# A change to a kernel

A Trainium2 kernel in raw Bass. Each change is traced through the code before it is run; then its result is given, and at the end why.

## The inputs

From the reference program:

~~~python
D_MODEL = 1024
BATCH = 1
SEQ = 512
DEPTH = 2
GRID_W = 64
CTX_LEN = 256
HEAD_DIM = 64
NA_HEADS = 4
NA_WIN_R = 8
NA_WIN_C = 16
NA_QCB = 16
NA_BAND = 32
FNET_GROUPS = 4
FNET_GROUP_DIM = 64
SWA_HEADS = 4
SWA_KV_HEADS = 2
SWA_WINDOW = 128
SWA_BLOCK = 128
HGRN_HEADS = 4
HGRN_DK = 64
HGRN_DV = 64
HGRN_CHUNK = 64
ROPE_THETA = 10000.0
EPS = 1e-6
W_A = NA_HEADS * HEAD_DIM
W_B = FNET_GROUPS * FNET_GROUP_DIM
W_C = SWA_HEADS * HEAD_DIM
W_C_KV = SWA_KV_HEADS * HEAD_DIM
W_DK = HGRN_HEADS * HGRN_DK
W_DV = HGRN_HEADS * HGRN_DV
D_MIX = W_A + W_B + W_C + W_DV
IN_SPLITS = (W_A, W_A, W_A, W_B, W_C, W_C_KV, W_C_KV, W_DK, W_DK, W_DK, W_DV, W_DV)
D_IN = sum(IN_SPLITS)
D_FF = -(-8 * D_MODEL // (3 * 256)) * 256
kernel_name = "hybrid_natten_fnet_swa_hgrn2_dit"
F32 = jnp.float32
_drawn_inputs = setup_inputs
def setup_inputs(seed: int = 0) -> dict:
    key = jax.random.key(seed)
    ks = jax.random.split(key, 20)
    nrm = lambda k, shape, s: jax.random.normal(k, shape, F32) * s
    return {
        'x': nrm(ks[0], (BATCH, SEQ, D_MODEL), 1.0),
        'c': nrm(ks[1], (BATCH, D_MODEL), 1.0),
        'ctx': nrm(ks[2], (BATCH, CTX_LEN, D_MODEL), 1.0),
        'c_ctx': nrm(ks[3], (D_MODEL,), 1.0),
        'w_ada': nrm(ks[4], (DEPTH, D_MODEL, 6 * D_MODEL), 0.5 * D_MODEL ** -0.5),
        'b_ada': nrm(ks[5], (DEPTH, 6 * D_MODEL), 0.02),
        'g_pre_mix': 1.0 + nrm(ks[6], (DEPTH, D_MODEL), 0.1),
        'g_post_mix': 1.0 + nrm(ks[7], (DEPTH, D_MODEL), 0.1),
        'g_pre_ffn': 1.0 + nrm(ks[8], (DEPTH, D_MODEL), 0.1),
        'g_post_ffn': 1.0 + nrm(ks[9], (DEPTH, D_MODEL), 0.1),
        'w_in': nrm(ks[10], (DEPTH, D_MODEL, D_IN), D_MODEL ** -0.5),
        'w_out': nrm(ks[11], (DEPTH, D_MIX, D_MODEL), D_MIX ** -0.5),
        'na_rpb': nrm(ks[12], (DEPTH, NA_HEADS, 2 * NA_WIN_R - 1, 2 * NA_WIN_C - 1), 0.2),
        'w_fnet': nrm(ks[13], (DEPTH, W_B, W_B), W_B ** -0.5),
        'swa_sink': nrm(ks[14], (DEPTH, SWA_HEADS), 1.0),
        'hgrn_lb_logits': nrm(ks[15], (2, DEPTH, W_DK), 1.0),
        'hgrn_norm_g': 1.0 + nrm(ks[16], (DEPTH, W_DV), 0.1),
        'w_ffn_in': nrm(ks[17], (DEPTH, D_MODEL, 2 * D_FF), D_MODEL ** -0.5),
        'w_ffn_out': nrm(ks[18], (DEPTH, D_FF, D_MODEL), D_FF ** -0.5),
    }
def setup_inputs(seed=0):
    import zlib
    import numpy as np
    out = dict(_drawn_inputs(seed))
    spreads = {}
    factors = {'na_rpb': 8.0, 'swa_sink': 8.0, 'hgrn_lb_logits': 3.341}
    for name, (base, spread) in spreads.items():
        noise = np.random.default_rng([zlib.crc32(name.encode()), seed]).standard_normal(out[name].shape)
        drawn = base * np.exp(spread * noise) if base else spread * noise
        out[name] = __import__('jax').numpy.asarray(drawn.astype(out[name].dtype))
    for name, factor in factors.items():
        out[name] = (out[name] * factor).astype(out[name].dtype)
    return out
~~~

## The kernel

This version passes the check below. Parts that the changes do not touch are left out, as marked.

~~~python
from contextlib import ExitStack
import numpy as np
import concourse.bass as bass
from concourse import mybir
from concourse.alu_op_type import AluOpType as ALU
ACT = mybir.ActivationFunctionType
AX_X = mybir.AxisListType.X
F32 = mybir.dt.float32
F32R = mybir.dt.float32r
U8 = mybir.dt.uint8
P = 128
D = 1024
NC = D // P
LAT, CTX = 512, 256
TOK = LAT + CTX
DEPTH = 2
DFF = 2816
GRID_W, ROWS = 64, LAT // 64
HD = 64
EPS = 1e-6
NEG = -1e30
SCALE = HD ** -0.5
KA, VA, KS, VS, FF, FB, IV, QA, UB, QS, QD, GD = 0, 2, 4, 5, 6, 8, 10, 12, 14, 16, 18, 20
N_PROJ, N_PROJ_CTX = 22, 12
ADA_ORDER = tuple(range(12)) + tuple(range(16, 40)) + tuple(range(12, 16))
PROJ_ORDER = (tuple(range(FF, QA)) + tuple(range(QD, N_PROJ)) + tuple(range(FF)) + tuple(range(QS, QD))
              + tuple(range(QA, QS)))
N_ALONE = 8
FFN_CHUNKS = (8, 8, 6)
RING = 3
N_OUT = NC
SH1, SC1, GT1, SH2, SC2, GT2 = (NC * i for i in range(6))
N_ADA = 6 * NC
ADA_FIRST = (SC1 + NC) // 2
G_PRE_MIX, G_POST_MIX, G_PRE_FFN, G_POST_FFN = range(4)
RPB_W = 64
RPB_PAD = 16
BAND = 32
BAND0 = (0, 8, 24, 32)
LEVELS = 7
ROOT_TABLES = "natural_log_exp_and_others"
KEYS = 640
STREAMS = ((0, LAT, 0), (LAT, TOK, 1))
HALF = TOK // 2
def tile_counts(layer):
    g = layer * 49
    at = {"proj": g}
    g += N_PROJ // 2
    at["wout"] = g
    g += N_OUT // 2
    for p, kc in enumerate(FFN_CHUNKS):
        at["in", p] = g
        g += kc
        at["out", p] = g
        g += N_OUT // 2
    at["end"] = g
    return at
N_PAIRS = tile_counts(DEPTH - 1)["end"]
N_TILES = 2 * N_PAIRS
def block_width(l, blk):
    return TOK if l < DEPTH - 1 or blk < N_PROJ_CTX else LAT
STEP_AT = (0, 7, 10, 14, 16, 19) + tuple(19 + 3 * n for n in range(1, 13)) + \
    (57, 58, 60, 61, 63, 64, 66, 67, 70, 72, 75, 77) + (80, 84, 86, 88, 90, 93, 96)
N_STEPS = len(STEP_AT)
def steps_after(l):
    w = [block_width(l, blk) for blk in PROJ_ORDER[N_ALONE:]]
    total, past, given = NC * sum(w), 0, 0
    table = [[0] * NC for _ in PROJ_ORDER]
    for b, width in enumerate(w):
        for k in range(NC):
            past += width
            while given < N_STEPS and STEP_AT[given] * total < 100 * past:
                table[N_ALONE + b][k] += 1
                given += 1
    assert given == N_STEPS
    return table
def backwards(ap):
    dims = [list(d) for d in ap.ap]
    step, n = dims[-1]
    return bass.AP(ap.tensor, ap.offset + step * (n - 1), dims[:-1] + [[-step, n]])
def pieces(T):
    return ((0, HALF, 0), (HALF, TOK, 512)) if T == TOK else ((0, LAT, 0),)
def product_of(bank, T):
    return bank[:].rearrange("p (b t) -> p b t", b=2)[:, :, 0:HALF] if T == TOK else bank[:, 0:LAT]
def as_product(row, T):
    return row.rearrange("p (b t) -> p b t", b=2) if T == TOK else row
def attention_plan(kind, layer):
    return [(True, t) for t in range(4)] + ([(False, t) for t in range(2)] if layer < DEPTH - 1 else [])
def hybrid_kernel(nc, xT, cvec, wstream, adaT, badaT, gT, rpb, wf, sink, lbT, hgT, dftL, dftC, dftD, rotm,
                  rope, swamask, namask, lvmask, sqc, out):
    with ExitStack() as ctx:
        def sem(name):
            return ctx.enter_context(nc.semaphore(name))
        top = [(nc.sbuf_base + 63) // 64 * 64]
        ctx.enter_context(nc.sbuf_tensor("arena", [P, 212_600], U8))
        def region(nbytes):
            top[0] += nbytes
            return top[0] - nbytes
        def at(name, shape, dt, base, off=0):
            return nc.alloc_sbuf_tensor_at(name, shape, dt, offset=base + off)
        CH = TOK * 4
# ... lines 102 to 109 left out
        u_at = r_big
# ... lines 111 to 124 left out
        def small(name, shape, dt=F32):
            n = int(np.prod(shape[1:])) * (4 if dt == F32 else 1)
            small_top[0] += (n + 31) // 32 * 32
            assert small_top[0] <= 5700
            return at(name, shape, dt, r_sm, small_top[0] - (n + 31) // 32 * 32)
# ... lines 130 to 138 left out
        col_gg = small("col_gg", [P, NC, 2])
        eps_c = small("eps_c", [P, 1])
        sinks = small("sinks", [P, DEPTH, 4])
        sink8 = small("sink8", [P, DEPTH, 4])
        lbc = small("lbc", [P, 2, DEPTH, 2])
        lb = small("lb", [P, 2, 2])
        lb1 = small("lb1", [P, 2, 2])
        lbt = small("lbt", [P, 2, 2, 2])
        hgain = small("hgain", [P, DEPTH, 2])
        mx = small("mx", [P, 2, 2])
        nb = small("nb", [P, 3, 2])
        sums = small("sums", [P, 3, 2])
        rinv = small("rinv", [P, 3, 2])
        hmask = small("hmask", [P, LEVELS - 1, HD], U8)
        ident64 = small("ident64", [P, HD])
        fn_l = at("fn_l", [P, 4, 2, LAT], F32, u_at, FF * CH)
        fn_d = at("fn_d", [P, 2 * P], F32, u_at, FF * CH + 16384)
        fn_c = at("fn_c", [P, 2, 2, CTX], F32, u_at, QD * CH)
        fn_w = at("fn_w", [P, 2, 2 * P], F32, u_at, QD * CH + 4096)
        fn_ab = at("fn_ab", [P, 6, 4 * P], F32, u_at, KA * CH)
        fn_f = at("fn_f", [P, 2, TOK], F32, u_at, KS * CH)
        s_sb = at("s_sb", [P, 3, 2, 656], F32, r_h)
        pt_sb = at("pt_sb", [P, 2, 2 * KEYS], F32, r_h, 15744)
        na_b = at("na_b", [P, 9, 256], F32, u_at, FF * CH + 8704)
        na_v = at("na_v", [P, 2, 2, 256], F32, r_f, 2 * CH + 2048)
        na_r = at("na_r", [P, 2, 1024], F32, u_at, FF * CH)
        na_m = at("na_m", [P, 4, BAND], F32, u_at, FF * CH + 8192)
        na_q = at("na_q", [P, 2, 2, P], F32, r_f, 4 * CH)
        na_vs = at("na_vs", [P, 2, 2, 256], F32, r_f, 4 * CH + 2048)
        na_vc = at("na_vc", [P, 2, 256], F32, r_f, 2 * CH)
        sw_m = at("sw_m", [P, 3, 640], F32, r_h, 25984)
        sw_t_l = [at(f"sw_t{l}", [P, 2, LAT], F32, (r_x, r_cb)[l]) for l in range(DEPTH)]
        sw_v_l = [at(f"sw_v{l}", [P, 6, P], F32, (r_x, r_cb)[l], 4096) for l in range(DEPTH)]
        sw_cs = at("sw_cs", [P, 2, LAT], F32, u_at, QD * CH + 6144)
        sw_r = at("sw_r", [P, P], F32, u_at, QD * CH + 10240)
        def pair(name, shape, *homes):
            return [[at(f"{name}{l}{p}", shape(l), F32, *homes[l](p)) for p in range(2)] for l in range(DEPTH)]
# ... lines 176 to 189 left out
        psum = ctx.enter_context(nc.psum_tensor("psum", [P, 4096], F32))
        ps = [psum[:, 1024 * i:1024 * i + 1024] for i in range(4)]
# ... lines 192 to 202 left out
        x_ld = [sem(f"x_loaded{k}") for k in range(2)]
        s_in, s_cin, s_cb = sem("inputs_loaded"), sem("c_loaded"), sem("c_activated")
        s_out = sem("output_stored")
        consts_done = sem("small_consts_done")
        dve_chain, act_chain, pool_chain = sem("dve_chain"), sem("act_chain"), sem("pool_chain")
        sq_sum = sem("squares_summed")
        ada_0_ld = [sem(f"ada_first_loaded{k}") for k in range(ADA_FIRST)]
        ada_0_done = sem("ada_first_done")
        sq_ready, sq_used = sem("squares_ready"), sem("squares_used")
        rstd_ready = sem("rstd_ready")
        scaled = sem("scaled_ready")
        hhi_ready, hlo_ready = sem("h_hi_ready"), sem("h_lo_ready")
        x_upd, pn_m = sem("x_updated"), sem("post_norm_scaled")
        mix_done = sem("mixer_done")
        fn_ld, fn_a, fn_abe = sem("fnet_loaded"), sem("fnet_channels"), sem("fnet_channels_copied")
        fn_t, fn_te, fn_o = sem("fnet_tokens"), sem("fnet_tokens_copied"), sem("fnet_out")
        at_ld, rope_ld = sem("swa_masks_loaded"), sem("rope_tables_loaded")
        na_ld = [sem(f"na_bias_loaded{u}") for u in range(2)]
        na_mask = sem("na_mask_loaded")
        na_bias, na_st = sem("na_bias_ready"), sem("na_block_staged")
        at_pre, at_pre_c = sem("attention_v_transposed"), sem("attention_v_copied")
        rope_p, rope_d = sem("rope_rotated"), sem("rope_done")
        at_s, at_m, at_n, at_p = sem("scores"), sem("score_max"), sem("score_max_negated"), sem("probs")
        at_r, at_k = sem("prob_sums_inverted"), sem("sink_column_restored")
        at_t, at_tc, at_pv = sem("probs_transposed"), sem("probs_t_copied"), sem("pv_done")
        at_q, at_o = sem("probs_scaled"), sem("attention_out_copied")
        nv_t, nv_c = sem("na_v_transposed"), sem("na_v_copied")
        hg_ld, hg_gate, hg_mc = sem("hgrn_masks_loaded"), sem("hgrn_gates"), sem("hgrn_masks_converted")
        hg_f = sem("hgrn_gates_bounded")
        def by_pair(name):
            return [sem(f"{name}{p}") for p in range(2)]
# ... lines 234 to 242 left out
        TP = [tile_counts(l) for l in range(DEPTH)]
        full = [l < DEPTH - 1 for l in range(DEPTH)]
        width = [TOK if f else LAT for f in full]
        MIXERS = 3
        MIX_ORDER = (6, 7, 0, 1, 4, 5, 2, 3)
# ... lines 248 to 254 left out
        def attention_tiles(l):
            return [(kind,) + t for kind in ("na", "swa") for t in attention_plan(kind, l)]
        def heads(kind, r):
            if kind == "na":
                return [(2 * r + j, QA + r, r, j) for j in range(2)]
            return [(2 * j + (r ^ j), QS + (r ^ j), j, r ^ j) for j in range(2)]
        def local_keys(kind):
            return 384 if kind == "swa" else 256
        def key_count(kind, lat, i):
            return local_keys(kind) * lat + CTX
        def score_columns(s, kind, lat, i):
            if kind == "na":
                return [1024 * (s % 2) + 512 * j + 256 - 256 * lat for j in range(2)]
            if lat:
                return [1024 * j + 128 for j in range(2)]
            return [1024 * j + 512 * (s % 2) for j in range(2)]
        def totals(l, p, i, off):
            if i == 0:
                return u_t[:, FF + p, 0:1], 2 * TOK
            return ha_l[l][p][:, 0, off:off + 1], TOK
        def facing(rows, m, blocks):
            step, n = rows.ap[1]
            return bass.AP(rows.tensor, rows.offset, [list(rows.ap[0]), [step + m, 2], [2 * m, blocks], [1, m]])
        def decay_across(l, p, i, off, blocks, back):
            a, rows = totals(l, p, i, off)
            m = 1 << i
            if back:
                return bass.AP(a.tensor, a.offset + rows + 1, [list(a.ap[0]), [-rows - 1, 2], [2, blocks], [0, m]])
            return bass.AP(a.tensor, a.offset + 1, [list(a.ap[0]), [rows - 1, 2], [2, blocks], [0, m]])
        LEVEL_AT = [0, 0] + [TOK - (TOK >> i) for i in range(1, LEVELS)]
        def tile_source(k):
            for l in range(DEPTH):
                b = k - 2 * TP[l]["proj"]
                if 0 <= b < N_PROJ:
                    return k - b + PROJ_ORDER[b]
            return k
        STEPS = [steps_after(l) for l in range(DEPTH)]
        def first_units(k):
            return ada_0[0][:, 2 * k:2 * k + 2] if k < 6 else ada_0[1][:, 2 * k - 12:2 * k - 10]
        @block.sync
        def _(sp):
# ... lines 296 to 304 left out
            def stream(k0, k1):
                for k in range(k0, k1):
                    sp.wait_ge(blk_done, k - RING + 1)
                    sp.dma_start(raw[:, k % RING], wstream[tile_source(k)]).then_inc(raw_ld[k % RING], 16)
            def bias_table(l, cb):
                if cb >= 2:
                    sp.wait_ge(na_bias, 4 * l + cb - 1)
                for rq in range(ROWS):
                    off = (l * 15 + 7 - rq) * 4 * RPB_W + BAND0[cb] - 16 * cb + RPB_PAD
                    src = bass.AP(rpb.tensor, off, [[1, 16], [RPB_W, 4 * ROWS], [1, BAND]])
                    dst = na_r[16 * rq:16 * rq + 16, cb % 2].rearrange("p (n c) -> p n c", c=BAND)
                    sp.dma_start(dst, src).then_inc(na_ld[cb % 2], 16)
            def attention_tables(l):
                sp.wait_ge(mix_done, MIXERS * l + 1)
                sp.dma_start(sw_r[:], rotm).then_inc(rope_ld, 16)
                sp.dma_start(sw_cs[:], rope).then_inc(rope_ld, 16)
                sp.dma_start(na_m[:], namask).then_inc(na_mask, 16)
                for cb in range(2):
                    bias_table(l, cb)
# ... lines 324 to 343 left out
        def _(pool):
            def ada_loads(p0, n):
                for q in range(p0, p0 + n):
                    for u in range(2):
                        pool.wait_ge(ada_done, 4 * q + (2 * u - 1))
                        pool.dma_start(ada_w[:, u], adaT[2 * ADA_ORDER[q] + (2 * ADA_FIRST + u)]).then_inc(ada_ld[u], 16)
            chain = [0]
            def link(ins):
                chain[0] += 1
                ins.then_inc(pool_chain, 1)
                pool.wait_ge(pool_chain, chain[0])
            def squares(g0, b0, n, T):
                for b in range(b0, min(b0 + n, N_OUT - 1)):
                    pool.wait_ge(bank_free[b % 2], g0 + b // 2 + 2)
                    f = f_t[:, b, 0:T]
                    link(pool.tensor_tensor(sq[:, 1 if b == 0 else 0, 0:T], f, f, ALU.mult))
                    if b:
                        link(pool.tensor_tensor(sq[:, 1, 0:T], sq[:, 1, 0:T], sq[:, 0, 0:T], ALU.add))
                    if b == N_OUT - 2:
                        pool.sem_inc(sq_sum, 1)
# ... lines 364 to 375 left out
            for l in range(DEPTH):
                if l == 0:
                    ada_loads(1, 8)
                def stage(cb):
# ... lines 380 to 386 left out
                    for r in range(2):
                        q = u_t[:, QA + r, 0:LAT].rearrange("p (r c) -> p r c", c=GRID_W)
                        ins = pool.tensor_copy(na_q[:, cb % 2, r].rearrange("p (r c) -> p r c", c=16),
                                               backwards(q[:, :, 16 * cb:16 * cb + 16]))
                    ins.then_inc(na_st, 1)
                pool.wait_ge(mix_done, MIXERS * l + 1)
                for k in range(2):
                    pool.wait_ge(bank_free[k], TP[l]["proj"] + PROJ_ORDER.index(QA + k) // 2 + 2)
                for cb in range(4):
                    stage(cb)
                pool.dma_start(fn_c[:], dftC).then_inc(fn_ld, 16)
                pool.dma_start(fn_w[:], wf[l]).then_inc(fn_ld, 16)
                pool.wait_ge(at_m, 2 * unit0["swa", l])
                pool.dma_start(fn_d[:], dftD).then_inc(fn_ld, 16)
                pool.dma_start(fn_l[:], dftL).then_inc(fn_ld, 16)
                if l == 0:
                    pool.wait_ge(mix_done, 2)
# ... lines 404 to 417 left out
        def _(act):
            chain = [0]
            def link(ins):
                chain[0] += 1
                ins.then_inc(act_chain, 1)
                act.wait_ge(act_chain, chain[0])
            def split_hi(k):
                if k < N_TILES:
                    act.wait_ge(raw_ld[k % RING], 16 * (k // RING + 1))
                    act.activation(w_hi[:, k % RING].rearrange("p c n -> p (c n)"), raw[:, k % RING], ACT.Copy)\
                       .then_inc(w_hi_done, 1)
            def copy_phase(g0, n, dst, b0, T):
                for b in range(2 * n):
                    k = 2 * g0 + b
                    split_hi(k + 2)
                    act.wait_ge(blk_done, k + 1)
                    act.activation(as_product(dst[:, b0 + b, 0:T], T), product_of(ps[b % 2], T), ACT.Copy)\
                       .then_inc(bank_free[b % 2], 1)
            def project(l, b):
                blk = PROJ_ORDER[b]
                T = block_width(l, blk)
                act.wait_ge(blk_done, 2 * TP[l]["proj"] + b + 1)
                act.activation(as_product(u_t[:, blk, 0:T], T), product_of(ps[b % 2], T),
                               ACT.Silu if blk >= QD else ACT.Copy).then_inc(bank_free[b % 2], 1)
            def projections(l):
                g0 = 2 * TP[l]["proj"]
# ... lines 444 to 458 left out
            def recurrence(l):
                T = width[l]
                hk, hs, hd, hkt, hms = hk_l[l], hs_l[l], hd_l[l], hkt_l[l], hms_l[l]
                def stage_keys(i, p):
                    m = 1 << i
                    if i:
                        act.wait_ge(hg_u[p], 7 * l + i)
                        act.wait_ge(hg_a[p], 8 * l + i + 1)
                    else:
                        act.wait_ge(hg_gate, 2 * l + p + 1)
                        if l:
                            act.wait_ge(hg_f, 2 * p + 2)
                    act.activation(hs[p][:, 0:T].rearrange("p (n two m) -> p two n m", two=2, m=m),
                                   facing(hk[p][:], m, T // (2 * m)), ACT.Copy).then_inc(hg_s[p], 1)
                for p in range(2):
                    for d in range(2):
                        fz = u_t[:, (FF, FB)[d] + p, :]
                        link(act.activation(hk[p][:, d], fz, ACT.Sigmoid, scale=-1.0))
                        ins = act.activation(fz, fz, ACT.Sigmoid)
                    ins.then_inc(hg_gate, 1)
                    if l == 0:
                        stage_keys(0, p)
# ... lines 481 to 500 left out
                for d in (1, 0):
                    for p in range(2):
                        act.wait_ge(hg_kt[p], 2 * l + 2 - d)
                        act.activation(hkt[p][:, d], ps[2 + p][:, 0:TOK], ACT.Copy).then_inc(hg_ktc[p], 1)
                        yield
                    for p in range(2):
# ... lines 507 to 520 left out
            def splits_only(g0, n):
                for b in range(2 * n):
                    split_hi(2 * g0 + b + 2)
            def ffn_in(g0, n, T):
                for i in range(n):
                    k = 2 * (g0 + i)
                    split_hi(k + 2)
                    act.wait_ge(blk_done, k + 1)
                    act.wait_ge(bank_free[1], i + (g0 + 1))
                    act.activation(as_product(tmp[:, 0, 0:T], T), product_of(ps[0], T), ACT.Silu)\
                       .then_inc(bank_free[0], 1)
                    split_hi(k + 3)
                    act.wait_ge(bank_free[1], i + (g0 + 2))
                    act.activation(hid_hi[:, i, 0:T], tmp[:, 1, 0:T], ACT.Copy).then_inc(hid_hi_done, 1)
            nsq, nn = [0], [0]
            def mean_square(src, T, ready):
                for c in range(NC):
                    ready(c)
                    if nsq[0] >= 2:
                        act.wait_ge(sq_used, nsq[0] - 1)
                    act.activation(sq[:, c % 2, 0:T], src[:, c, 0:T], ACT.Square).then_inc(sq_ready, 1)
                    nsq[0] += 1
                inverse_root(T)
            def inverse_root(T):
                act.wait_ge(sq_used, nsq[0])
                link(act.activation(lnms[:, 0:T], ps[2][:, 0:T], ACT.Ln, bias=eps_c[:, 0:1], scale=1.0 / D))
                act.activation(rstd[:, 0:T], lnms[:, 0:T], ACT.Exp, scale=-0.5).then_inc(rstd_ready, 1)
            def late_mean_square(T):
                act.activation(lnms[:, 0:T], f_t[:, NC - 1, 0:T], ACT.Square).then_inc(sq_ready, 1)
                nsq[0] += 1
                inverse_root(T)
            def pre_norm(T, ready):
                mean_square(x, T, ready)
                for c in range(NC):
                    for lo, hi, v in STREAMS[:2 if T == TOK else 1]:
                        act.wait_ge(scaled, nn[0] + 1)
                        nn[0] += 1
                        act.activation(h_hi[:, c, lo:hi], tmp[:, c % 2, lo:hi], ACT.Identity,
                                       bias=col_sh[:, c, v:v + 1]).then_inc(hhi_ready, 1)
            def attention(l):
# ... lines 561 to 564 left out
                for s in range(U + 2):
                    if s >= 2:
# ... lines 567 to 569 left out
                        if u0 + v >= 2:
                            act.wait_ge(at_pv, u0 + v - 1)
                        act.activation(pt_sb[:, v % 2, 0:2 * n], pt_ps[:, 0:2 * n], ACT.Copy).then_inc(at_tc, 1)
                    if s < U:
                        n = key_count(*tiles[s // 2])
# ... lines 575 to 588 left out
            for u in range(2):
                act.wait_ge(raw_ld[u], 16)
                act.activation(w_hi[:, u].rearrange("p c n -> p (c n)"), raw[:, u], ACT.Copy).then_inc(w_hi_done, 1)
            for l in range(DEPTH):
                tp, T = TP[l], width[l]
                if l == 0:
                    act.wait_ge(s_in, 16 * 6)
                    act.wait_ge(consts_done, 1)
                    pre_norm(TOK, lambda c: act.wait_ge(x_ld[2 * c // NC], 16))
                    act.wait_ge(consts_done, 2)
                    act.activation(lbt[:], lbt[:], ACT.Exp).then_inc(consts_done, 1)
                else:
                    pre_norm(TOK, lambda c: act.wait_ge(x_upd, 2 * l * NC - NC + c + 1))
                projections(l)
                attention(l)
                for j in range(T // P):
                    act.wait_ge(fn_a, sum(width[:l]) // P + j + 1)
                    act.activation(fn_ab[:, j], ps[j % 2][:, 0:512], ACT.Copy).then_inc(fn_abe, 1)
                for n, c in enumerate(MIX_ORDER):
                    act.wait_ge(mix_done, MIXERS * l + (2 if n < NC - 2 else 3))
                    act.activation(h_hi[:, c, 0:T], f_t[:, c, 0:T], ACT.Copy).then_inc(hhi_ready, 1)
                copy_phase(tp["wout"], N_OUT // 2, f_t, 0, T)
                act.wait_ge(bank_free[0], tp["wout"] + N_OUT // 2 + 1)
                act.wait_ge(bank_free[1], tp["wout"] + N_OUT // 2 + 1)
                late_mean_square(T)
                pre_norm(T, lambda c: act.wait_ge(x_upd, 2 * l * NC + c + 1))
                for p, kc in enumerate(FFN_CHUNKS):
                    ffn_in(tp["in", p], kc, T)
                    if p == len(FFN_CHUNKS) - 1:
                        act.preload_act_table_set(ROOT_TABLES)
                    if p == 0:
                        copy_phase(tp["out", p], N_OUT // 2, f_t, 0, T)
                    else:
                        splits_only(tp["out", p], N_OUT // 2)
# ... lines 623 to 626 left out
        def _(pe):
            def passes(tile, k, rhs_hi, rhs_lo, T, begin, end):
                u, slot = tile % 2, tile % RING
                for w, r, first, last in ((w_hi, rhs_hi, begin, False), (w_hi, rhs_lo, False, False),
                                          (w_lo, rhs_hi, False, end)):
                    for lo, hi, at in pieces(T):
                        mm = pe.matmul(ps[u][:, at:at + hi - lo], w[:, slot, k], r[:, k, lo:hi], start=first, stop=last)
                return mm
            def side_by_side(g0, rhs_hi, rhs_lo, kc, T, ready, order):
                for u in range(2):
                    pe.wait_ge(w_lo_done, 2 * g0 + u + 1)
                    pe.wait_ge(bank_free[u], g0 + 1)
                for n, k in enumerate(order):
                    ready(n)
                    for u in range(2):
                        mm = passes(2 * g0 + u, k, rhs_hi, rhs_lo, T, n == 0, n == kc - 1)
                        if n == kc - 1:
                            mm.then_inc(blk_done, 1)
            def product_phase(g0, n, rhs_hi, rhs_lo, kc, T, ready=None, order=range(NC)):
                if ready:
                    side_by_side(g0, rhs_hi, rhs_lo, kc, T, ready, order[:kc])
                for b in range(2 if ready else 0, 2 * n):
                    pe.wait_ge(w_lo_done, 2 * g0 + b + 1)
                    pe.wait_ge(bank_free[b % 2], b // 2 + (g0 + 1))
                    for k in range(kc):
                        mm = passes(2 * g0 + b, k, rhs_hi, rhs_lo, T, k == 0, k == kc - 1)
                    mm.then_inc(blk_done, 1)
# ... lines 654 to 667 left out
            def mean_square(T):
                for c in range(NC):
                    pe.wait_ge(sq_ready, nsq[0] + 1)
                    for lo, hi, _ in STREAMS[:2 if T == TOK else 1]:
                        mm = pe.matmul(ps[2][:, lo:hi], ones, sq[:, c % 2, lo:hi], start=c == 0, stop=c == NC - 1)
                    mm.then_inc(sq_used, 1)
                    nsq[0] += 1
            late = [0]
            def late_mean_square(T):
                late[0] += 1
                for j, (ready, count, src) in enumerate(((sq_sum, late[0], sq[:, 1]), (sq_ready, nsq[0] + 1, lnms))):
                    pe.wait_ge(ready, count)
                    for lo, hi, _ in STREAMS[:2 if T == TOK else 1]:
                        mm = pe.matmul(ps[2][:, lo:hi], ones, src[:, lo:hi], start=j == 0, stop=j == 1)
                mm.then_inc(sq_used, 1)
                nsq[0] += 1
            def fourier(l):
                T = width[l]
                pe.wait_ge(fn_ld, 64 * (l + 1))
                done = sum(width[:l]) // P
                for j in range(T // P):
                    if j >= 2:
                        pe.wait_ge(fn_abe, done + j - 1)
                    for b in range(2):
                        mm = pe.matmul(ps[j % 2][:, 256 * b:256 * b + 256], u_t[:, UB + b, P * j:P * j + P],
                                       fn_d[:], start=True, stop=True)
                    mm.then_inc(fn_a, 1)
                pe.wait_ge(fn_abe, done + T // P)
                for b in range(2):
                    for lo, hi, m, tab in ((0, LAT, 4, fn_l), (LAT, TOK, 2, fn_c))[:2 if T == TOK else 1]:
                        for j in range(m):
                            for part in range(2):
                                mm = pe.matmul(ps[b][:, lo:hi],
                                               fn_ab[:, lo // P + j, 256 * b + P * part:256 * b + P * part + P],
                                               tab[:, j, part], start=j + part == 0, stop=j == m - 1 and part == 1)
                    mm.then_inc(fn_t, 1)
                pe.wait_ge(fn_te, 2 * (l + 1))
                for n in range(2):
                    for lo, hi, _ in STREAMS[:2 if T == TOK else 1]:
                        for b in range(2):
                            mm = pe.matmul(ps[2 + n][:, lo:hi], fn_w[:, b, P * n:P * n + P], fn_f[:, b, lo:hi],
                                           start=b == 0, stop=b == 1)
                    mm.then_inc(fn_o, 1)
            def band_v(l, i):
                pe.wait_ge(na_st, 4 * l + i + 1)
                pe.wait_ge(nv_c, 5 * l + i + 1)
                for j in range(2):
                    for p in range(2):
                        mm = pe.transpose(ps_v[:, j, P * p:P * p + P], na_vs[:, i % 2, p, P * j:P * j + P], ident)
                mm.then_inc(nv_t, 1)
            def attention_prepared(l):
# ... lines 719 to 740 left out
            def attention(l):
                tiles = attention_tiles(l)
                u0, t0 = unit0["na", l], tile0["na", l]
                U = 2 * len(tiles)
                def scores(s):
                    kind, lat, i = tiles[s // 2]
                    L = local_keys(kind)
# ... lines 748 to 771 left out
                def transposes(v):
                    n = key_count(*tiles[v // 2])
                    if u0 + v >= 1:
                        pe.wait_ge(at_tc, u0 + v)
                    for j in range(2):
                        pe.wait_ge(at_q, 2 * (u0 + v) + j + 1)
                        for c in range(n // P):
                            o = KEYS - n + P * c
                            mm = pe.transpose(pt_ps[:, n * j + P * c:n * j + P * c + P], s_sb[:, v % 3, j, o:o + P], ident)
                    mm.then_inc(at_t, 1)
# ... lines 782 to 828 left out
            def recurrence(l):
                T = width[l]
# ... lines 831 to 900 left out
            def chunks_split(parts):
                base = hh[0]
                hh[0] += NC * parts
                return lambda k: pe.wait_ge(hlo_ready, base + (k + 1) * parts)
# ... lines 905 to 925 left out
        def _(dve):
            chain = [0]
            def link(ins):
                chain[0] += 1
                ins.then_inc(dve_chain, 1)
                dve.wait_ge(dve_chain, chain[0])
            def split_lo(k):
                if k < N_TILES:
                    dve.wait_ge(w_hi_done, k + 1)
                    dve.tensor_tensor(w_lo[:, k % RING].rearrange("p c n -> p (c n)"), raw[:, k % RING],
                                      w_hi[:, k % RING].rearrange("p c n -> p (c n)").bitcast(F32), ALU.subtract)\
                       .then_inc(w_lo_done, 1)
            def ada_pair(q):
                l, ql = (ADA_ORDER[q] + ADA_FIRST) // (N_ADA // 2), (ADA_ORDER[q] + ADA_FIRST) % (N_ADA // 2)
                dve.wait_ge(ada_copied, q + 1)
                for u in range(2):
                    dve.wait_ge(ada_ld[u], 16 * q + 16)
                    for v in range(2):
                        dve.wait_ge(ada_done, 4 * q + (2 * u + v + 1))
                        dve.tensor_tensor_reduce(ps[3][:], ada_w[:, u], c_b[:, v], 1.0, 0.0, ALU.mult, ALU.add,
                                                 ada_t[:, u, v:v + 1]).then_inc(ada_done, 1)
                dve.wait_ge(ada_done, 4 * q + 5)
                dst = ada_c[l][:].rearrange("p n v -> p (n v)")[:, 4 * ql:4 * ql + 4]
                dve.tensor_copy(dst, ada_t[:].rearrange("p u v -> p (u v)")).then_inc(ada_copied, 1)
            def lo_phase(g0, n, ada=(0, 0), add=False, T=TOK):
                for i in range(n):
                    for u in range(2):
                        k = 2 * (g0 + i) + u
                        split_lo(k + 2)
                        if add:
                            dve.wait_ge(blk_done, k + 1)
                            dst = f_t[:, 2 * i + u, 0:T]
                            dve.tensor_tensor(as_product(dst, T), as_product(dst, T), product_of(ps[u], T), ALU.add)\
                               .then_inc(bank_free[u], 1)
                    if i < ada[1]:
                        ada_pair(i + ada[0])
            def ffn_in(g0, q0, n, T, ada):
                for i in range(n):
# ... lines 964 to 973 left out
                    dve.tensor_tensor(hid_lo[:, i, 0:T], tmp[:, 1, 0:T], hid_hi[:, i, 0:T].bitcast(F32),
                                      ALU.subtract).then_inc(hid_lo_done, 1)
                    if i < ada[1]:
                        ada_pair(i + ada[0])
            def cols(l, chunk0, dst):
                b = bada[:, l, chunk0:chunk0 + NC].unsqueeze(2).to_broadcast([P, NC, 2])
                link(dve.tensor_tensor(dst[:], ada_c[l][:, chunk0:chunk0 + NC], b, ALU.add))
            def gain(l, which):
                return gcol[:, l, which].unsqueeze(2).to_broadcast([P, NC, 2])
            nrs, nhi, nlo, nm, nx = [0], [0], [0], [0], [0]
            def pre_norm(l, sh, sc, g, T):
# ... lines 985 to 990 left out
                for c in range(NC + 1):
                    if c >= 2:
                        dve.wait_ge(hlo_ready, nlo[0])
                    if c < NC:
                        for lo, hi, v in st:
                            dve.scalar_tensor_tensor(tmp[:, c % 2, lo:hi], x[:, c, lo:hi], col_gs[:, c, v:v + 1],
                                                     rstd[:, lo:hi], ALU.mult, ALU.mult).then_inc(scaled, 1)
                    if c:
                        for lo, hi, v in st:
# ... lines 1000 to 1002 left out
                            dve.scalar_tensor_tensor(h_lo[:, c - 1, lo:hi], tmp[:, (c - 1) % 2, lo:hi],
                                                     col_sh[:, c - 1, v:v + 1], h_hi[:, c - 1, lo:hi].bitcast(F32),
                                                     ALU.add, ALU.subtract).then_inc(hlo_ready, 1)
                dve.wait_ge(hlo_ready, nlo[0])
            def post_norm(l, gt, g, T):
# ... lines 1008 to 1012 left out
                for c in range(NC + 1):
                    if c < NC:
                        for lo, hi, v in st:
                            dve.scalar_tensor_tensor(f_t[:, c, lo:hi], f_t[:, c, lo:hi], col_gg[:, c, v:v + 1],
                                                     rstd[:, lo:hi], ALU.mult, ALU.mult).then_inc(pn_m, 1)
                    if c:
                        dve.wait_ge(pn_m, nm[0] + c * len(st))
                        dve.tensor_tensor(x[:, c - 1, 0:T], x[:, c - 1, 0:T], f_t[:, c - 1, 0:T], ALU.add)\
                           .then_inc(x_upd, 1)
# ... lines 1022 to 1024 left out
            def band_bias(l, cb):
                if cb >= 2:
                    dve.wait_ge(at_m, 2 * (unit0["na", l] + 2 * (cb - 1)))
                dve.wait_ge(na_ld[cb % 2], 16 * ROWS * (2 * l + cb // 2 + 1))
                for h in range(4):
                    v = na_b[:, 4 * (cb % 2) + h].rearrange("p (r c) -> p r c", c=BAND)
                    m = na_m[:, cb].unsqueeze(1).to_broadcast([P, ROWS, BAND])
                    r = na_r[:, cb % 2].rearrange("p (r h c) -> p r h c", r=ROWS, h=4)[:, :, h]
                    ins = dve.scalar_tensor_tensor(v, r, 1.0 / SCALE, m, ALU.mult, ALU.add)
                ins.then_inc(na_bias, 1)
                dve.wait_ge(na_bias, 4 * l + cb + 1)
            def attention_prepared(l):
# ... lines 1037 to 1041 left out
                for n, blk in enumerate((KS, QS, QS + 1)):
# ... lines 1043 to 1046 left out
                    link(dve.tensor_tensor(sw_t[:, 1], u_t[:, blk, 0:LAT], sw_cs[:, 0], ALU.mult))
                    dve.tensor_tensor(u_t[:, blk, 0:LAT], sw_t[:, 0], sw_t[:, 1], ALU.add).then_inc(rope_d, 1)
                    yield
                dve.memset(na_b[:, 8], 0.0)
# ... lines 1051 to 1061 left out
            def attention(l):
# ... lines 1063 to 1093 left out
                def normalise(v):
                    kind, n = tiles[v // 2][0], key_count(*tiles[v // 2])
                    dve.wait_ge(at_p, 2 * (u0 + v) + 2)
                    dve.reciprocal(rinv[:, v % 3], sums[:, v % 3]).then_inc(at_r, 1)
                    if kind == "swa":
                        a = (v + 1) % 2
                        dve.tensor_copy(s_sb[:, v % 3, :, KEYS], sink8[:, l, a:4 - a:3 - 2 * a]).then_inc(at_k, 1)
                    dve.wait_ge(at_r, u0 + v + 1)
                    for j in range(2):
                        p = s_sb[:, v % 3, j, KEYS - n:KEYS]
                        dve.tensor_scalar(p, p, rinv[:, v % 3, j:j + 1], None, ALU.mult).then_inc(at_q, 1)
                def out_copy(t):
# ... lines 1106 to 1113 left out
                    else:
                        o = P * i if lat else LAT + P * i
                        dst = dst[:, :, o:o + P]
                        src = src.rearrange("p (b t) -> p b t", b=2)
                    dve.tensor_copy(dst, src).then_inc(at_o, 1)
                for k in range(3):
                    a = k % 2
                    ins = dve.tensor_copy(s_sb[:, (s_swa + k) % 3, :, KEYS], sink8[:, l, a:4 - a:3 - 2 * a])
                link(ins)
                for s in range(U + 3):
# ... lines 1124 to 1133 left out
                    if s >= 3 and (s - 3) % 2 == 1:
                        out_copy((s - 3) // 2)
                dve.wait_ge(at_o, t0 + len(tiles))
                dve.sem_inc(mix_done, 1)
            def level_masks():
                dve.wait_ge(hg_ld, 16)
                for g in range(2):
                    r, t = slice(64 * g, 64 * g + 64), slice(64 * g, 64 * g + 64)
                    dve.tensor_tensor(hmask[r], hmask_f[r, 0:LEVELS - 1, t], hmask_f[r, LEVELS:2 * LEVELS - 1, t], ALU.add)\
                       .then_inc(hg_mc, 1)
                link(dve.tensor_tensor(ident64[:], ident[:, 0:64], ident[:, 64:128], ALU.add))
                dve.wait_ge(hg_mc, 2)
# ... lines 1146 to 1160 left out
            def recurrence(l):
                T = width[l]
# ... lines 1163 to 1166 left out
                def halves(bank):
                    return bank[:].rearrange("p (h t) -> p h t", h=2)[:, :, 0:T // 2].rearrange("p h (c t) -> p h c t", t=HD)
                def compact(p):
                    return hd[p][:, :, 0:T // 2].rearrange("p h (c t) -> p h c t", t=HD)
                def keys_up(i, p):
                    dve.wait_ge(hg_s[p], 7 * l + i + 1)
                    nbk = TOK >> (i + 1)
                    k = facing(hk[p][:], 1 << i, nbk)
                    dve.tensor_tensor(k, k, decay_across(l, p, i, LEVEL_AT[i], nbk, False), ALU.mult).then_inc(hg_u[p], 1)
                def queries_up(i, p):
                    dve.wait_ge(hg_a[p], 8 * l + i + 2)
                    nq = T >> (i + 1)
                    q = facing(hq[p][:], 1 << i, nq)
                    dve.tensor_tensor(q, q, decay_across(l, p, i, LEVEL_AT[i], nq, True), ALU.mult).then_inc(hg_q[p], 1)
                def mask_in(i, p):
                    dve.wait_ge(hg_a[p], 8 * l + i + 2)
                    dve.wait_ge(hg_m[p], 7 * l + i + 1)
                    mask = hmask[:, i].unsqueeze(1).unsqueeze(1).to_broadcast([P, 2, nch, HD])
                    dve.copy_predicated(compact(p), mask, halves(ps[2 + p])).then_inc(hg_m[p], 1)
                for p in range(2):
# ... lines 1187 to 1189 left out
                    for d in range(2 if l else 0):
# ... lines 1191 to 1193 left out
                        dve.sem_inc(hg_f, 1)
                    dve.tensor_tensor(ho[p][:, 0:T], hk[p][:, 0, 0:T], hk[p][:, 1, 0:T], ALU.add).then_inc(hg_init[p], 1)
                    for d in range(2):
                        ins = dve.tensor_tensor(hq[p][:, 1 - d, 0:T], u_t[:, QD + p, 0:T],
                                                u_t[:, (FF, FB)[d] + p, 0:T], ALU.mult)
                    ins.then_inc(hg_q[p], 1)
                    for i in range(LEVELS):
                        nbk = TOK >> (i + 1)
# ... lines 1202 to 1238 left out
                    yield
                for p in range(2):
                    dve.wait_ge(hg_rs[p], l + 1)
                    link(dve.scalar_tensor_tensor(hatt[p][:, 0, 0:T], hatt[p][:, 1, 0:T], hgain[:, l, p:p + 1],
                                                  hkt[p][:, 1, 0:T], ALU.mult, ALU.mult))
                    link(dve.tensor_tensor(f_t[:, 6 + p, 0:T], hatt[p][:, 0, 0:T], u_t[:, GD + p, 0:T], ALU.mult))
                    if p:
                        dve.sem_inc(mix_done, 1)
                    yield
                yield from attention_prepared(l)
            def fourier(l):
                T = width[l]
                for b in range(2):
                    if l == 0:
                        ada_pair(8 + b)
                    dve.wait_ge(fn_t, 2 * l + b + 1)
                    dve.tensor_copy(fn_f[:, b, 0:T], ps[b][:, 0:T]).then_inc(fn_te, 1)
                for n in range(2):
                    dve.wait_ge(fn_o, 2 * l + n + 1)
                    ins = dve.tensor_copy(f_t[:, 2 + n, 0:T], ps[2 + n][:, 0:T])
                ins.then_inc(mix_done, 1)
            def gate_bounds():
                link(dve.tensor_scalar(sink8[:], sinks[:], 1.0 / SCALE, None, ALU.mult))
                dve.tensor_scalar(sinks[:], sinks[:], -1.0, None, ALU.mult)
                link(dve.tensor_tensor(lb[:], lbc[:, :, 0], lbc[:, :, 1], ALU.max))
                for j in range(2):
                    ins = dve.tensor_tensor(lbt[:, j], lbc[:, :, j], lb[:], ALU.subtract)
                ins.then_inc(consts_done, 1)
                dve.wait_ge(consts_done, 3)
                link(dve.tensor_tensor(lb1[:], lbt[:, 0], lbt[:, 1], ALU.add))
                link(dve.reciprocal(lb1[:], lb1[:]))
                link(dve.tensor_tensor(lb[:], lbt[:, 1], lb1[:], ALU.mult))
                link(dve.tensor_tensor(lb1[:], lbt[:, 0], lb1[:], ALU.mult))
# ... lines 1272 to 1275 left out
            for k in range(2 * ADA_FIRST):
                if k % 2 == 0:
                    dve.wait_ge(ada_0_ld[k // 2], 16)
                for v in range(2):
                    if 2 * k + v:
                        dve.wait_ge(ada_0_done, 2 * k + v)
                    dve.tensor_tensor_reduce(ps[3][:], first_units(k // 2)[:, k % 2], c_b[:, v], 1.0, 0.0, ALU.mult,
                                             ALU.add, ada_c[0][:, k, v:v + 1]).then_inc(ada_0_done, 1)
            for u in range(2):
                dve.wait_ge(w_hi_done, u + 1)
# ... lines 1286 to 1292 left out
            for l in range(DEPTH):
# ... lines 1294 to 1304 left out
                for n, c in enumerate(MIX_ORDER):
# ... lines 1306 to 1310 left out
                    dve.tensor_tensor(h_lo[:, c, 0:T], f_t[:, c, 0:T], h_hi[:, c, 0:T].bitcast(F32),
                                      ALU.subtract).then_inc(hlo_ready, 1)
                for i in range(N_OUT // 2):
                    for u in range(2):
# ... lines 1315 to 1328 left out
ORDER = ((4, 5, 0, 1, 2, 3), (5, 4, 3, 2, 1, 0))
def _tile(w):
    t = np.zeros((P, NC, P), w.dtype)
    t[:, :w.shape[0] // P] = w.reshape(-1, P, P).transpose(1, 0, 2)
    return t.reshape(P, NC * P)
# ... lines 1334 to 1338 left out
    for l in range(DEPTH):
        tiles += [_tile(w_in[l][:, np.asarray(c)]) for c in cols]
        tiles += [_tile(w_out[l][:, P * o:P * o + P]) for o in range(NC)]
        j = 0
        for kc in FFN_CHUNKS:
            for c in range(j, j + kc):
                tiles += [_tile(w_ffn_in[l][:, h * DFF + P * c:h * DFF + P * c + P]) for h in range(2)]
            tiles += [_tile(w_ffn_out[l][P * j:P * (j + kc), P * o:P * o + P]) for o in range(NC)]
            j += kc
    return np.stack(tiles)
def _tables():
    f = np.float32
    tok, ch = np.arange(LAT), np.arange(HD)
    def dft(n):
        a = 2 * np.pi * (np.outer(np.arange(n), np.arange(n)) % n) / n
        t = np.stack([np.cos(a), -np.sin(a)], 1) / np.sqrt(n * HD)
        return t.reshape(n // P, P, 2, n).transpose(1, 0, 2, 3).astype(f)
    a = 2 * np.pi * (np.outer(ch, ch) % HD) / HD
    dftd = np.concatenate([np.kron(np.eye(2), np.cos(a)), np.kron(np.eye(2), np.sin(a))], 1).astype(f)
    d = np.arange(P)
    rot = np.zeros((P, P), f)
    first = d % 32 < 16
    rot[d[first] + 16, d[first]] = -1
    rot[d[~first] - 16, d[~first]] = 1
    freq = 10000.0 ** (-(d % 16) / 16)
    pos = np.where((d % HD < 32)[:, None], tok // GRID_W, tok % GRID_W)
    rope = np.stack([np.cos(pos * freq[:, None]), np.sin(pos * freq[:, None])], 1).astype(f)
    swa = np.zeros((P, 3, 640), f)
    for kind in range(3):
        rel = np.arange(384) - P * kind - d[:, None]
        swa[:, kind, :384] = np.where(np.abs(rel) <= 128, 0, NEG)
    na = np.zeros((P, 4, BAND), f)
# ... lines 1371 to 1385 left out
def kernel(x, c, ctx, c_ctx, w_ada, b_ada, g_pre_mix, g_post_mix, g_pre_ffn, g_post_ffn, w_in, w_out, na_rpb, w_fnet,
# ... lines 1387 to 1406 left out
    args = {k: nc.dram_tensor(f"in_{k}", arrays[f"in_{k}"].shape, mybir.dt.from_np(arrays[f"in_{k}"].dtype),
                              kind="ExternalInput").ap() for k in a}
    out = nc.dram_tensor("out_xT", (D, LAT), F32, kind="ExternalOutput").ap()
# ... lines 1410 to 1413 left out
~~~

## The check

Each version is built for the chip and then run in the instruction-level simulator with its race detector on. The run must end, and the outputs must be finite and agree with the reference within bounds. A version can fail by a data race, a semaphore race, a deadlock, NaN or inf, wrong values, a read of memory that it has not written, or a refusal by the build. The simulator fills memory that was never written with NaN and refuses most reads of bytes that still belong to an earlier tile.

## Change 1, to the kernel above

~~~diff
--- before.py
+++ after.py
@@ -42,6 +42,9 @@
 KEYS = 640
 STREAMS = ((0, LAT, 0), (LAT, TOK, 1))
 HALF = TOK // 2
+FOLDED = LAT // 2 + 1 + CTX // 2 + 1
+def folded_streams(T):
+    return ((0, LAT, LAT // P, 0), (LAT, CTX, CTX // P, LAT // 2 + 1))[:2 if T == TOK else 1]
 def tile_counts(layer):
     g = layer * 49
     at = {"proj": g}
@@ -151,9 +154,10 @@
         rinv = small("rinv", [P, 3, 2])
         hmask = small("hmask", [P, LEVELS - 1, HD], U8)
         ident64 = small("ident64", [P, HD])
-        fn_l = at("fn_l", [P, 4, 2, LAT], F32, u_at, FF * CH)
+        fn_l = at("fn_l", [P, 4, LAT], F32, u_at, FF * CH)
+        fn_z = [at(f"fn_z{b}", [P, FOLDED], F32, u_at, FF * CH + 8192 + 2048 * b) for b in range(2)]
         fn_d = at("fn_d", [P, 2 * P], F32, u_at, FF * CH + 16384)
-        fn_c = at("fn_c", [P, 2, 2, CTX], F32, u_at, QD * CH)
+        fn_c = at("fn_c", [P, 2, CTX], F32, u_at, QD * CH)
         fn_w = at("fn_w", [P, 2, 2 * P], F32, u_at, QD * CH + 4096)
         fn_ab = at("fn_ab", [P, 6, 4 * P], F32, u_at, KA * CH)
         fn_f = at("fn_f", [P, 2, TOK], F32, u_at, KS * CH)
@@ -215,7 +219,8 @@
         x_upd, pn_m = sem("x_updated"), sem("post_norm_scaled")
         mix_done = sem("mixer_done")
         fn_ld, fn_a, fn_abe = sem("fnet_loaded"), sem("fnet_channels"), sem("fnet_channels_copied")
-        fn_t, fn_te, fn_o = sem("fnet_tokens"), sem("fnet_tokens_copied"), sem("fnet_out")
+        fn_t, fn_te, fn_o = sem("fnet_tokens"), sem("fnet_tokens_folded"), sem("fnet_out")
+        fn_s, fn_sc = sem("fnet_sine_sums"), sem("fnet_sine_sums_copied")
         at_ld, rope_ld = sem("swa_masks_loaded"), sem("rope_tables_loaded")
         na_ld = [sem(f"na_bias_loaded{u}") for u in range(2)]
         na_mask = sem("na_mask_loaded")
@@ -604,6 +609,11 @@
                 for j in range(T // P):
                     act.wait_ge(fn_a, sum(width[:l]) // P + j + 1)
                     act.activation(fn_ab[:, j], ps[j % 2][:, 0:512], ACT.Copy).then_inc(fn_abe, 1)
+                for b in range(2):
+                    act.wait_ge(fn_s, 2 * l + b + 1)
+                    for lo, n, _, z in folded_streams(T):
+                        act.activation(fn_z[b][:, z + 1:z + n // 2], ps[b][:, 512 + z + 1:512 + z + n // 2], ACT.Copy)\
+                           .then_inc(fn_sc, 1)
                 for n, c in enumerate(MIX_ORDER):
                     act.wait_ge(mix_done, MIXERS * l + (2 if n < NC - 2 else 3))
                     act.activation(h_hi[:, c, 0:T], f_t[:, c, 0:T], ACT.Copy).then_inc(hhi_ready, 1)
@@ -694,13 +704,15 @@
                     mm.then_inc(fn_a, 1)
                 pe.wait_ge(fn_abe, done + T // P)
                 for b in range(2):
-                    for lo, hi, m, tab in ((0, LAT, 4, fn_l), (LAT, TOK, 2, fn_c))[:2 if T == TOK else 1]:
-                        for j in range(m):
-                            for part in range(2):
-                                mm = pe.matmul(ps[b][:, lo:hi],
-                                               fn_ab[:, lo // P + j, 256 * b + P * part:256 * b + P * part + P],
-                                               tab[:, j, part], start=j + part == 0, stop=j == m - 1 and part == 1)
-                    mm.then_inc(fn_t, 1)
+                    for part in (1, 0):
+                        for lo, n, blocks, z in folded_streams(T):
+                            tab, columns = fn_c if lo else fn_l, (slice(0, n // 2 + 1), slice(n // 2 + 1, n))[part]
+                            at0 = 512 + z + 1 if part else z
+                            dst = ps[b][:, at0:at0 + columns.stop - columns.start]
+                            for j in range(blocks):
+                                mm = pe.matmul(dst, fn_ab[:, lo // P + j, 256 * b + P * part:256 * b + P * part + P],
+                                               tab[:, j, columns], start=j == 0, stop=j == blocks - 1)
+                        mm.then_inc(fn_s if part else fn_t, 1)
                 pe.wait_ge(fn_te, 2 * (l + 1))
                 for n in range(2):
                     for lo, hi, _ in STREAMS[:2 if T == TOK else 1]:
@@ -1251,8 +1263,21 @@
                 for b in range(2):
                     if l == 0:
                         ada_pair(8 + b)
+                    if b == 0:
+                        for z in range(4):
+                            at0 = (0, LAT // 2, LAT // 2 + 1, FOLDED - 1)[z]
+                            for row in fn_z:
+                                ins = dve.memset(row[:, at0:at0 + 1], 0.0)
+                        link(ins)
+                    st = folded_streams(T)
                     dve.wait_ge(fn_t, 2 * l + b + 1)
-                    dve.tensor_copy(fn_f[:, b, 0:T], ps[b][:, 0:T]).then_inc(fn_te, 1)
+                    dve.wait_ge(fn_sc, 4 * l + len(st) * (b + 1))
+                    for lo, n, _, z in st:
+                        cosines = ps[b][:, z:z + n // 2 + 1]
+                        dve.tensor_tensor(fn_f[:, b, lo:lo + n // 2 + 1], cosines, fn_z[b][:, z:z + n // 2 + 1], ALU.add)
+                        ins = dve.tensor_tensor(backwards(fn_f[:, b, lo + n // 2 + 1:lo + n]), cosines[:, 1:n // 2],
+                                                fn_z[b][:, z + 1:z + n // 2], ALU.subtract)
+                    ins.then_inc(fn_te, 1)
                 for n in range(2):
                     dve.wait_ge(fn_o, 2 * l + n + 1)
                     ins = dve.tensor_copy(f_t[:, 2 + n, 0:T], ps[2 + n][:, 0:T])
@@ -1351,8 +1376,8 @@
     tok, ch = np.arange(LAT), np.arange(HD)
     def dft(n):
         a = 2 * np.pi * (np.outer(np.arange(n), np.arange(n)) % n) / n
-        t = np.stack([np.cos(a), -np.sin(a)], 1) / np.sqrt(n * HD)
-        return t.reshape(n // P, P, 2, n).transpose(1, 0, 2, 3).astype(f)
+        t = np.concatenate([np.cos(a)[:, :n // 2 + 1], -np.sin(a)[:, 1:n // 2]], 1) / np.sqrt(n * HD)
+        return t.reshape(n // P, P, n).transpose(1, 0, 2).astype(f)
     a = 2 * np.pi * (np.outer(ch, ch) % HD) / HD
     dftd = np.concatenate([np.kron(np.eye(2), np.cos(a)), np.kron(np.eye(2), np.sin(a))], 1).astype(f)
     d = np.arange(P)
~~~

### Trace

1. Hunks in order.
- Constants: `FOLDED` = 257 + 129 = 386. `folded_streams(T)` gives (0, 512, 4, 0) and, for T = 768 only, (512, 256, 2, 257).
- Buffers: `fn_l` becomes [P,4,512], `fn_c` becomes [P,2,256], and `fn_z0`/`fn_z1` [P,386] sit at FF*CH + 8192 and + 10240.
- Semaphores: `fn_s` and `fn_sc` are added; `fn_te` gets a new name string only.
- ACT: after the `fn_ab` copies, it copies sine sums from `ps[b]` columns 512 and up into `fn_z[b]`.
- PE: the token DFT runs part 1, then part 0, with half the columns each.
- DVE: border memsets, then an add and a reversed subtract into `fn_f`, replacing one copy.
- Host: `dft(n)` emits cosine columns 0..n/2 and negative sine columns 1..n/2-1.

2. Do the host tables match the tiles? For n = 512, the cosine part has 257 columns and the sine part has 255, in all 512. `reshape(4, 128, 512).transpose(1, 0, 2)` is (128, 4, 512), which is `fn_l`. For n = 256 it is 129 + 127 = 256, giving (128, 2, 256), which is `fn_c`. The DRAM shape comes from the array itself (`arrays[f"in_{k}"].shape`). The number of DMAs on `fn_ld` is still 4 per layer, so `pe.wait_ge(fn_ld, 64 * (l + 1))` still counts all of them.

3. Space in bytes relative to FF*CH.
- `fn_l` is 0..8192, `fn_z0` 8192..9736, `fn_z1` 10240..11784 and `fn_d` 16384..18432, so these four do not overlap.
- `fn_c` takes 2048 bytes, below `fn_w` at 4096.
- The old `fn_l` occupied 0..16384, so the new buffers use only bytes the Fourier step already held.

4. The nearest earlier tenants of the `fn_z` bytes are `na_m` (8192..8704) and `na_b` (8704..17920). Can the memsets or ACT's copies overtake a reader?
- `na_m` is read by DVE in `band_bias`, followed by `dve.wait_ge(na_bias, 4 * l + cb + 1)`.
- Reuse of an `na_b` slot is gated by `at_m`, the same semaphore that gates the passing code's DMA over these bytes: `pool.wait_ge(at_m, 2 * unit0["swa", l])`.
- The DVE memsets follow `attention`, which ends with `dve.wait_ge(at_o, t0 + len(tiles))`.
- ACT's writes need `fn_s`, issued by PE after its attention work, whose transposes wait on `at_q`, which `normalise` increments after the `at_p` wait. The lines in `score_max` that name the `na_b` reader are left out, but `at_m` covers that reader.

5. PE columns.
- Layer 0, b = 0, part 1, latent: table columns 257..511 (255), `at0` = 513, dst 513..767.
- Part 1, context: columns 129..255 (127), `at0` = 512 + 257 + 1 = 770, dst 770..896.
- Part 0: dst 0..256 (257 wide) and 257..385 (129 wide).
- `ps[b]` spans two banks, 0..511 and 512..1023. Part 0 stays in the first and part 1 in the second. No matmul crosses a bank or passes 512 columns.

6. Two groups share a bank, each with `start=j == 0`. Is a partial sum lost? The latent group finishes j = 0..3 before the context group issues its start. The Trainium skill's PSUM page says a start clears the bits of the bank and not its data, so only a group still open would suffer. None is open; the finished latent values stay readable. The two `fn_ab` halves of 256 columns are already produced this way.

7. Layer 1 newly writes the upper bank of `ps[0]` and `ps[1]`: formerly T = 512 wrote only 0..511. Could a score reader still be active there? The sliding-window latent scores use columns `1024 * j + 128` onward, and therefore both banks. PE finishes attention only after its transposes, each behind `pe.wait_ge(at_q, ...)`. `at_q` comes from `normalise`, which waits `at_p` for that same unit, and the probabilities exist only after the scores were consumed. Then `pe.wait_ge(fn_abe, done + T // P)` covers ACT's lower-bank reads. The upper bank has no pending reader on the printed chain.

8. ACT/PE/DVE bank overlap.
- ACT reads `ps[b]` 513..767 and 770..896 after `fn_s` while PE may write `ps[b]` 0..385: different banks.
- PE moves on to `ps[1]` while ACT and DVE are on `ps[0]`.
- DVE reads the lower bank after `fn_t`, and PE's next use of `ps[0]` is the output projection, after PE has passed `fn_te`. DVE increments that only after its `fn_sc` wait, so ACT's reads are ordered too.
- `ada_pair` writes `ps[3]`; PE touches `ps[2 + n]` only after `fn_te` reaches 2(l+1), later than both pairs.

9. Semaphore values.
- `fn_s` and `fn_t` are incremented once per b, at the `part` level: 1, 2 in layer 0 and 3, 4 in layer 1. The waits are `2 * l + b + 1`, the same numbers.
- `fn_sc` is incremented once per stream: layer 0 gives 2, then 4; layer 1 gives 5, then 6. DVE waits `4 * l + len(st) * (b + 1)`: 2, 4, then 4 + 1 = 5 and 4 + 2 = 6.
- Each semaphore has one incrementing engine. PE matmuls complete in order, and ACT is a strict FIFO.

10. Is there a cycle? PE passes all four b/part groups with no wait between them. ACT needs only `fn_s`, which arrives without DVE. DVE needs `fn_t` and `fn_sc`. PE then needs `fn_te`. ACT's `mix_done` waits follow its new loop; the first six `h_hi` copies behind it wait only for the count of 3l+2, which DVE reaches after attention, and nothing in PE's or DVE's Fourier work needs the last two. The chain is acyclic.

11. Is every `fn_z` element read by DVE written?
- ACT writes 1..255 and 258..384.
- The memsets write 0, 256, 257 and 385, in both rows, repeated for each layer since `b == 0` recurs.
- The reads are 0..256 and 257..385, plus the inner ranges; layer 1 reads only 0..256.
- The last memset is linked and waited before the reads, covering the earlier ones in the FIFO. ACT's bytes and the memset bytes are disjoint, so their mutual order does not matter.

12. Arithmetic. With C the cosine sum and S the sum with negative sine, output k is C + S and output n-k is C - S, since sine changes sign. The reversed destination for latent is `fn_f` 257..511 walked from 511 down: k = 1 lands at 511 and k = 255 at 257. For context the destination is 641..767, where k = 1 lands at 767 and k = 127 at 641. Lengths are 255/255/255 and 127/127/127. Columns 0 and n/2 add zero, where sine vanishes.

13. Operand legality. Each `tensor_tensor` has one PSUM input and one SBUF input, writing SBUF in fp32. The skill's VectorE page lets one read port serve each tensor in 1x mode with any stride; the step of -1 is in the last dim, not the partition dim. `backwards` copies dim 0 unchanged. All starts, odd columns included, are multiples of 4 bytes. Source and destination of the subtract do not overlap.

14. `fn_te` is incremented on the last subtract only. Are the up to three earlier writes covered? DVE is a strict FIFO with a pipeline drain between ops, and a completion on the last op is how `na_bias` and the Fourier `mix_done` already publish several writes. PE reads `fn_f` only after that.

15. The next writer of the `fn_z` bytes is DVE, into `hid_lo` in the same layer's FFN, after its `hhi_ready` wait for copies that ACT made once it had waited `mix_done` at 3l+3. DVE increments that after `fn_o`, hence after its own `fn_z` reads. The two extra semaphores count against the 256 on the core, of which some are reserved; the full total is not printed.

16. Weighing: no fault was found. The riskiest new access is layer 1's write to columns 513..767 of `ps[0]`/`ps[1]`, closed by PE's `at_q` waits and `pe.wait_ge(fn_abe, done + T // P)`. Next is the reuse of `na_m`/`na_b` bytes by `fn_z`, closed by `dve.wait_ge(at_o, t0 + len(tiles))` and the `fn_s` wait. The forecast is that the version passes, with some residue for the reversed destination and unseen attention lines.

Verdict before the run: it passes the check (chance of passing: 88 in 100).

### Result

The version passed the check.

## Why change 1 passed

A near version failed with a data race:

~~~text
PsumBankConflict: PSUM bank conflict (core 0): Activation READ(psum) and the earlier PE WRITE(psum) both use PSUM bank 0, partitions 0-31, and nothing orders them: the earlier instruction is PE instruction #2063 and engine Activation is only synchronized with PE instructions through #2059.
Prior Instruction I-4886 :  PE Matmult out=[dt.float32@psum_set:[[4096, 128], [1, 257]]] in=[dt.float32@fn_l_91_set+1536:[[2048, 128], [1, 257]], dt.float32@fn_ab_97_set+1536:[[3072, 128], [1, 128]]] start_tensor_calc=False stop_tensor_calc=True tile_size=(128, 128) tile_position=(0, 0) 
[cut]
~~~

From that version to this one:

~~~diff
--- before.py
+++ after.py
@@ -613,5 +613,5 @@
                     act.wait_ge(fn_s, 2 * l + b + 1)
                     for lo, n, _, z in folded_streams(T):
-                        act.activation(fn_z[b][:, z + 1:z + n // 2], ps[b][:, lo + n // 2 + 1:lo + n], ACT.Copy)\
+                        act.activation(fn_z[b][:, z + 1:z + n // 2], ps[b][:, 512 + z + 1:512 + z + n // 2], ACT.Copy)\
                            .then_inc(fn_sc, 1)
                 for n, c in enumerate(MIX_ORDER):
@@ -706,7 +706,8 @@
                 for b in range(2):
                     for part in (1, 0):
-                        for lo, n, blocks, _ in folded_streams(T):
+                        for lo, n, blocks, z in folded_streams(T):
                             tab, columns = fn_c if lo else fn_l, (slice(0, n // 2 + 1), slice(n // 2 + 1, n))[part]
-                            dst = ps[b][:, lo:lo + n][:, columns]
+                            at0 = 512 + z + 1 if part else z
+                            dst = ps[b][:, at0:at0 + columns.stop - columns.start]
                             for j in range(blocks):
                                 mm = pe.matmul(dst, fn_ab[:, lo // P + j, 256 * b + P * part:256 * b + P * part + P],
@@ -1273,5 +1274,5 @@
                     dve.wait_ge(fn_sc, 4 * l + len(st) * (b + 1))
                     for lo, n, _, z in st:
-                        cosines = ps[b][:, lo:lo + n // 2 + 1]
+                        cosines = ps[b][:, z:z + n // 2 + 1]
                         dve.tensor_tensor(fn_f[:, b, lo:lo + n // 2 + 1], cosines, fn_z[b][:, z:z + n // 2 + 1], ALU.add)
                         ins = dve.tensor_tensor(backwards(fn_f[:, b, lo + n // 2 + 1:lo + n]), cosines[:, 1:n // 2],
~~~

The place most likely to break is between PE and ACT. PE signals `fn_s` after the sine groups and goes straight on to the cosine groups, while ACT is still reading the sine sums. No wait holds PE there, so only separate banks keep the two apart. `at0 = 512 + z + 1 if part else z` does this: sine sums take columns 513..767 and 770..896 of `ps[b]` (second bank), and cosines take 0..256 and 257..385 (first bank).

The near version used `dst = ps[b][:, lo:lo + n][:, columns]`. Latent sine sums then sat at 257..511 and cosines at 0..256, in one bank. The message shows it: the PE write has `[1, 257]` output columns and `fn_l` and `fn_ab` both at +1536, which is b = 0, part 0, j = 3. ACT was synchronized only through #2059. The four latent cosine matmuls follow, and #2063 is the fourth. The ACT instruction is cut off; it is likely the copy of columns 257..511. The context stream had the same fault at 512..640 against 641..767 (not run to a message).

The deciding rule is in the message and agrees with the Trainium skill's PSUM page: two engines need ordering by bank and quadrant, even at disjoint columns. On trn2 such an overlap raises `PSUM_COLLISION` and mostly gives the reader wrong data.

The trace in hindsight. The forecast was right. Step 8 decided it, with step 5's column counts: sine reads and cosine writes use "different banks". Step 16 ranked layer 1's upper bank as riskiest, but the near run broke on the overlap that step 8 closes.

One number is false. Step 3 says "`fn_d` 16384..18432"; [P, 256] in F32 is 1024 bytes, so it ends at 17408, and the conclusion stands.

Steps 4 and 7 rested partly on left-out attention and main-loop lines. The pass settles them for the simulator only. Step 14 leaned on a "pipeline drain", which the skill says is no data-visibility fence; the pass settles that for the simulator, not the chip.

To carry over. When a PSUM result is split into two groups so that one engine reads the first while PE computes the second, work out each group's bank from its columns: disjoint columns in one bank and quadrant still need an ordering wait.
